# A change to a kernel

A Trainium2 kernel in raw Bass. Each change is traced through the code before it is run; then its result is given, and at the end why.

## The inputs

From the reference program:

~~~python
D_MODEL = 1024
BATCH = 1
SEQ = 1024
DEPTH = 1
GLA_HEADS = 4
GLA_DK = 64
GLA_DV = 128
GLA_GATE_RANK = 16
GLA_GATE_TAU = 16.0
GLA_CHUNK = 64
DIFF_HEADS = 4
DIFF_DH = 64
DIFF_DV = 2 * DIFF_DH
ROPE_THETA = 500000.0
ROPE_DIM = DIFF_DH // 4
Q_BLOCK = 128
NEG_INF = -1e30
GLA_QK_W = GLA_HEADS * GLA_DK
GLA_V_W = GLA_HEADS * GLA_DV
DIFF_QK_W = DIFF_HEADS * 2 * DIFF_DH
DIFF_V_W = DIFF_HEADS * DIFF_DV
IN_SIZES = (GLA_QK_W, GLA_QK_W, GLA_V_W, GLA_V_W, GLA_GATE_RANK,
            DIFF_QK_W, DIFF_QK_W, DIFF_V_W, D_MODEL, D_MODEL)
D_IN = sum(IN_SIZES)
N_GROUPS = 4
EXPERTS_PER_GROUP = 8
N_EXPERTS = N_GROUPS * EXPERTS_PER_GROUP
TOP_K = 2
D_EXPERT = 512
MOE_BLOCK = 128
NORM_EPS = 1e-6
N_MOD = 6
kernel_name = "hybrid_gla_diffattn_hmoe_block"
~~~

The reference program's inputs, by name, type and shape:

~~~text
x: float32 [1, 1024, 1024]
c: float32 [1, 1024]
positions: int32 [1, 1024]
ada_w: float32 [1, 1024, 6144]
ada_b: float32 [1, 6144]
norm1_g: float32 [1, 1024]
norm2_g: float32 [1, 1024]
w_in: float32 [1, 1024, 5136]
gla_alpha_up: float32 [1, 16, 256]
gla_alpha_b: float32 [1, 256]
gla_out_g: float32 [1, 128]
diff_q_g: float32 [1, 64]
diff_k_g: float32 [1, 64]
diff_lq1: float32 [1, 64]
diff_lk1: float32 [1, 64]
diff_lq2: float32 [1, 64]
diff_lk2: float32 [1, 64]
diff_out_g: float32 [1, 128]
w_branch_a: float32 [1, 512, 1024]
w_branch_b: float32 [1, 512, 1024]
w_out: float32 [1, 1024, 1024]
router_group_w: float32 [1, 1024, 4]
router_group_b: float32 [1, 4]
router_expert_w: float32 [1, 1024, 32]
router_expert_b: float32 [1, 32]
expert_w1: float32 [1, 32, 1024, 512]
expert_w3: float32 [1, 32, 1024, 512]
expert_w2: float32 [1, 32, 512, 1024]
~~~

## The kernel

This version passes the check below. Parts that the changes do not touch are left out, as marked.

~~~python
from contextlib import ExitStack
import numpy as np
import concourse.bass as bass
from concourse import mybir
ALU = mybir.AluOpType
ACT = mybir.ActivationFunctionType
AX = mybir.AxisListType
F32 = mybir.dt.float32
BF16 = mybir.dt.bfloat16
I32 = mybir.dt.int32
U32 = mybir.dt.uint32
ds = bass.ds
P = 128
T = 1024
D = 1024
NT = T // P
KT = D // P
NH = 4
DK = 64
DV = 128
HW = NH * DV
# ... lines 22 to 27 left out
EPS = 1e-6
# ... lines 29 to 38 left out
O_DQ, O_DK, O_DV, O_GA, O_GB = 1552, 2064, 2576, 3088, 4112
# ... lines 40 to 43 left out
PI = 3.14159
SEMS = """
c_ld early_ld small_ld fills_done consts_done mask0 ada_ld0 ada_ld1 ada_ld2 ada_ld3 ada_done
cact_e cact_1 rows_tr rows_cols mod1_ps mod1_done rope_step rope_arg rope_sin
lam_p lam_e lam_done
x_ld0 x_ld1 x_sq x_sd x_rs x_norm x_tr h_evd h_eva
w_ld proj_mm proj_free
# ... lines 51 to 61 stand in the diff
w13_ld0 w13_ld1 w2_ld0 w2_ld1 tig_ready tis_ready xg_ld0 xg_ld1 m_tr m_evd m_eva m1_mm m_silu m_hh m2_tr m_hhT m2_mm m_wt m_y sc_done0 sc_done1
ovf_ready
""".split()
N_EARLY = 9
N_SMALL = 14
def build(nc, io, out):
    with ExitStack() as ctx:
# ... lines 69 to 73 left out
        gw_ld, w13_ld, w2_ld, xg_ld = ([s["gw_ld0"], s["gw_ld1"]], [s["w13_ld0"], s["w13_ld1"]],
# ... lines 75 to 79 left out
        PS = ctx.enter_context(nc.psum_tensor("PS", [P, 8, 512], F32))
        def bank(b, n=1):
            return PS[:, b:b + n, :].rearrange("p b n -> p (b n)")
        R1 = sb("R1", [P, 12288])
        HT = sb("HT", [P, 8192])
        R2 = sb("R2", [P, 8192])
        R3 = sb("R3", [P, 8192])
        R4 = sb("R4", [P, 8192])
        WK = sb("WK", [P, 4096])
# ... lines 89 to 117 left out
        sso = sb("sso", [P, 2, NT * NH])
        xstat = sso[:, 1, 0:2 * NT].rearrange("p (x t) -> p x t", x=2)
# ... lines 120 to 130 left out
        cnt, extra, ovb, delta, ovf_f = (R2[:, 3584 + 32 * j:3616 + 32 * j] for j in range(5))
        ovf_f = ovf_f[:, 0:MAXOV + 1]
        rt_d = rt_tile("rt_dm", 2, NT)
        wide = R2[:, 0:2048].rearrange("p (x t n) -> p x t n", x=8, t=NT)
# ... lines 135 to 140 left out
        tab_fill = R2[:, 6144:6144 + 2 * (NBLK + 1)].bitcast(I32).rearrange("p (b c) -> p b c", c=2)
        ang = R2[:, 6272:6528].rearrange("p (x n) -> p x n", x=4)
        iota_i = R2[:, 6592:6624].bitcast(I32)
        pos_i = R2[:, 6624:6656].bitcast(I32)
        onesb = R4[:, 7168:7232].bitcast(BF16)
        before = R4[:, 7232:7296].bitcast(BF16)
        angi = R2[:, 6528:6592].bitcast(I32)
        lq = R2[:, 6656:6912].rearrange("p (x n) -> p x n", x=4)
        rows = R2[0:20, 6912:7040]
        sincos = R2[:, 7040:7168].rearrange("p (x t f) -> p x t f", x=2, t=NT)
        ssqk = WK[:, 768:896]
        rqk = WK[:, 896:1024].rearrange("p (t c) -> p t c", t=NT)
        tab = R2[:, 7680:7680 + 2 * NBLK].bitcast(I32).rearrange("p (b c) -> p b c", c=2)
        choice_b = R2[:, 3072:3072 + (2 * NT + 1) * NE // 2].bitcast(BF16).rearrange("p (t n) -> p t n", n=NE)
        U = R1[:, :].rearrange("p (t n) -> p t n", t=NT)
        hT = HT[:, :].rearrange("p (k t) -> p k t", k=KT)
        acc = R2[:, 0:6144].rearrange("p (g n) -> p g n", g=3)
        aw = [R4[:, 2048 * i:2048 * (i + 1)] for i in range(4)]
        wring = R3[:, :].rearrange("p (r k n) -> p r k n", r=2, k=KT)
        x_all = R1[:, 0:8192].rearrange("p (t n) -> p t n", t=NT)
        ropeb = WK[:, 0:768]
        junk = [WK[:, 2048 + 1024 * i:2048 + 1024 * (i + 1)] for i in range(2)]
        qT = R2[:, 0:4096].rearrange("p (h t) -> p h t", h=NH)
        kT = R2[:, 4096:8192].rearrange("p (h t) -> p h t", h=NH)
        qs, ks = R4[:, 0:1024], R4[:, 1024:2048]
        E = R4[:, 2048:6144].rearrange("p (u c n) -> p u c n", u=2, c=2)
        attn = [R4[:, 6144 + 1024 * i:6144 + 1024 * (i + 1)] for i in range(2)]
        attnT = [WK[:, 1024 * i:1024 * (i + 1)] for i in range(2)]
        oaT = R4[:, 0:4096].rearrange("p (h t) -> p h t", h=NH)
        obT = R4[:, 4096:8192].rearrange("p (h t) -> p h t", h=NH)
        alrT = WK[0:RANK + 1, 2048:3072]
        gv_tmp = R2[:, 4096:8192].rearrange("p (t n) -> p t n", t=NT)
        o_att = R2[:, 0:4096].rearrange("p (h t d) -> p h t d", h=NH, t=NT)
        sp = R4[:, 1024:3072]
        G, EB, ENB, EKD = (R2[:, 2048 * i:2048 * (i + 1)].rearrange("p (t n) -> p t n", t=NT)
                           for i in range(4))
        gl = [WK[:, 0:2304], R4[:, 0:2304]]
        qin, kin, kdc, vcp = ([g[:, 0:256] for g in gl], [g[:, 256:512] for g in gl],
                              [g[:, 512:768] for g in gl], [g[:, 768:1280] for g in gl])
        qkT = [g[:, 1280:1792].rearrange("p (x t) -> p x t", x=4) for g in gl]
        attS = [g[:, 1792:2304].rearrange("p (h t) -> p h t", h=4) for g in gl]
        S_in = [R4[:, 2304 + 256 * i:2560 + 256 * i].rearrange("p (h v) -> p h v", h=2) for i in range(2)]
# ... lines 183 to 188 stand in the diff
        ms = [R4[:, 6144 + 1024 * i:7168 + 1024 * i].rearrange("p (k t) -> p k t", k=KT) for i in range(2)]
        xn = [WK[:, 1024 * i:1024 * (i + 1)] for i in range(2)]
        h2T = [WK[:, 2048 + 1024 * i:3072 + 1024 * i].rearrange("p (k t) -> p k t", k=KT) for i in range(2)]
        earlier = R4[:, 6144:7168].rearrange("p (x y) -> p x y", y=NE)
        w13 = [HT[:, :].rearrange("p (w k n) -> p w k n", w=2, k=KT),
               R3[:, :].rearrange("p (w k n) -> p w k n", w=2, k=KT)]
        w2b = [R1[:, 8192:12288].rearrange("p (k n) -> p k n", k=4),
               R4[:, 0:4096].rearrange("p (k n) -> p k n", k=4)]
        xg = [R2[:, 1024 * i:1024 * (i + 1)] for i in range(2)]
        xT = [R2[:, 2048 + 1024 * i:3072 + 1024 * i].rearrange("p (k t) -> p k t", k=KT) for i in range(2)]
        yb = [R2[:, 4096 + 1024 * i:5120 + 1024 * i] for i in range(2)]
        sg, hh = R2[:, 6144:6656], R2[:, 6656:7168]
        hhT = R2[:, 7168:7680].rearrange("p (k t) -> p k t", k=4)
        zrow = R2[:, 7168:8192]
        w_in_v = io["w_in"].rearrange("(k p) n -> p k n", p=P)
        ada_v = io["ada_w"].rearrange("(p j) n -> p j n", j=KT)
        x_v = io["x"].rearrange("(t p) n -> t p n", p=P)
        out_v = out.rearrange("(t p) n -> t p n", p=P)
        xn_v = xn_rows.rearrange("(t p) n -> t p n", p=P)
        w1_v = io["expert_w1"].rearrange("e (k p) n -> e p k n", p=P)
        w3_v = io["expert_w3"].rearrange("e (k p) n -> e p k n", p=P)
        w2_v = io["expert_w2"].rearrange("e (k p) n -> e p k n", p=P)
        tab_v = slot_tab.rearrange("(b p) c -> p b c", p=P)
        def vec(name):
            return io[name].rearrange("(a n) -> a n", a=1)
# ... lines 214 to 222 left out
        def _(sp_):
            e = sp_
            n_small = {"early_ld": 0, "small_ld": 0}
            def small(dst, src, loaded="small_ld"):
                n_small[loaded] += 1
                e.dma_start(dst, src, allow_slow_non_contiguous=True).then_inc(s[loaded], 16)
            def load_ada(g, j, dynamic):
                if dynamic or g * KT + j >= 4:
                    e.wait_ge(s["ada_done"], g * KT + j - 3)
                e.dma_start(aw[j % 4], ada_v[:, j, ds(g * 2048, 2048)]).then_inc(ada_ld[j % 4], 16)
            e.dma_start(cact[:, 0, :], io["c"].rearrange("(p j) -> p j", j=KT)).then_inc(s["c_ld"], 16)
# ... lines 234 to 236 left out
            small(rows[0:8, :], io["norm1_g"].rearrange("(k p) -> k p", p=P), "early_ld")
            small(rows[8:16, :], io["norm2_g"].rearrange("(k p) -> k p", p=P), "early_ld")
# ... lines 239 to 249 left out
            e.dma_start(wring[:, 0], w_in_v[:, :, O_DQ:O_DQ + HW]).then_inc(s["w_ld"], 16)
            small(pos[:, :], io["positions"].rearrange("(t p) -> p t", p=P))
            small(gpre[:, 0, :], io["diff_q_g"][0:ROPE].partition_broadcast(P))
            small(gpre[:, 1, :], io["diff_k_g"][0:ROPE].partition_broadcast(P))
            for j, nm in enumerate(("diff_lq1", "diff_lk1", "diff_lq2", "diff_lk2")):
                small(lq[:, j, :], io[nm].partition_broadcast(P))
            small(rbias[:, 0:NG], io["router_group_b"].partition_broadcast(P))
            small(rbias[:, NG:NR], io["router_expert_b"].partition_broadcast(P))
            small(wr[:, :, 0:NG], io["router_group_w"].rearrange("(k p) n -> p k n", p=P))
            small(wr[:, :, NG:NR], io["router_expert_w"].rearrange("(k p) n -> p k n", p=P))
            small(aup[0:RANK, :], io["gla_alpha_up"])
            small(aup[RANK:RANK + 1, :], vec("gla_alpha_b"))
            small(wlr, w_in_v[:, :, O_GLR:O_GLR + RANK])
            assert n_small == {"early_ld": N_EARLY, "small_ld": N_SMALL}
            e.wait_ge(s["w_ld"], 16)
            e.dma_start(wring[:, 1], w_in_v[:, :, O_DK:O_DK + HW]).then_inc(s["w_ld"], 16)
            with e.Fori(1, 3) as g:
                for j in range(KT):
                    load_ada(g, j, True)
            e.wait_ge(s["consts_done"], 1)
            for u in range(2):
                e.dma_start(out_v[NT + u], zrow).then_inc(s["pad_st"], 16)
                e.dma_start(xn_v[NT + u], zrow).then_inc(s["pad_st"], 16)
            e.dma_start(tab_v, tab_fill[:, 0:NBLK, :]).then_inc(s["pad_st"], 16)
            for n, off in ((2, O_DV), (3, O_GQK), (4, O_GR), (5, O_GV)):
# ... lines 275 to 291 stand in the diff
            e.dma_start(w2b[0], w2_v[0]).then_inc(w2_ld[0], 16)
            e.wait_ge(s["g_mm"], 2 * KT)
            e.wait_ge(s["g_free"], 4 + 2 * KT)
            for u in range(2):
                e.dma_start(xh[u], x_v[u]).then_inc(xh_ld[u], 16)
            e.dma_start(w13[0][:, 0], w1_v[0]).then_inc(w13_ld[0], 16)
# ... lines 298 to 306 left out
            with e.Fori(0, NT // 2 - 1) as i:
# ... lines 308 to 324 left out
            with e.Fori(1, EPG) as i:
# ... lines 326 to 330 left out
            with e.If(n_ov > 0):
                with e.Fori(0, n_ov) as j:
                    ex = e.value_load(ovf[0:1, ds(j, 1)], min_val=0, max_val=NE - 1)
# ... lines 334 to 342 left out
        def _(e):
            e.memset(rows, 1.0)
            e.memset(aup, 0.0).then_inc(s["fills_done"], 1)
            e.memset(R2[:, 0:6144], 0.0).then_inc(s["fills_done"], 1)
# ... lines 347 to 386 left out
            e.memset(WK[0:32, 2048:3072], 1.0).then_inc(s["alr_ones"], 1)
# ... lines 388 to 390 left out
            e.wait_ge(s["obT_done"], NT)
# ... lines 392 to 395 left out
            with e.Fori(0, NT // 2) as i:
                for u in range(2):
                    t = 2 * i + u
                    wait_apart(e, (s["gla_o"], t + 1))
                    e.tensor_copy(vcp[u], U[:, t, 1024:1536]).then_inc(s["gla_vcopy"], 1)
            e.wait_ge(s["g_free"], 4 + 2 * KT)
            with e.Fori(0, NT // 2) as i:
                for u in range(2):
                    t = 2 * i + u
                    wait_apart(e, (s["mo_mm"], t + 1))
                    e.tensor_copy(ms[u], mT[:, :, ds(t * P, P)]).then_inc(s["ms_ready"], 1)
# ... lines 407 to 428 left out
            def gather(n, u):
                wait_apart(e, (s["m_tr"], n + 1))
                e.tensor_copy(tig[:, u, :], tab[:, ds(n, 1), 0:1].rearrange("p b c -> p (b c)")).then_inc(s["tig_ready"], 1)
# ... lines 432 to 434 left out
            def scatter(n, u, k):
                if not isinstance(k, int) or k > 0:
                    wait_apart(e, (sc_done[u], 16 * k))
                e.tensor_copy(tis[:, u, :], tab[:, ds(n, 1), 0:1].rearrange("p b c -> p (b c)")).then_inc(s["tis_ready"], 1)
                wait_apart(e, (s["tis_ready"], n + 1), (s["m_y"], n + 2))
                e.indirect_dma_start(out, bass.IndirectOffsetOnAxis(tis[:, u, :], 0), yb[u], None,
                                     compute_op=ALU.add).then_inc(sc_done[u], 16)
# ... lines 442 to 462 left out
        def _(e):
            def mm(o, l, r, a=True, z=True):
                return nc.tensor.matmul(o, l, r, start=a, stop=z)
# ... lines 466 to 483 left out
            def project(n):
                e.wait_ge(s["w_ld"], 16 * (n + 1))
                for t in range(NT):
                    e.wait_ge(s["proj_free"], n * NT + t + 1)
# ... lines 488 to 490 left out
                    last.then_inc(s["proj_mm"], 1)
# ... lines 492 to 494 left out
            e.wait_ge(s["proj_free"], 4 + 3 * NT)
# ... lines 496 to 503 left out
            for t in range(NT):
# ... lines 505 to 508 left out
                for h in range(2 * NH):
                    last = nc.tensor.transpose(bank(4 + 2 * (t % 2) + h // NH)[:, (h % NH) * P:(h % NH + 1) * P],
                                               U[:, t, h * P:(h + 1) * P], ident[:, :])
                last.then_inc(s["qk_tr"], 1)
            e.wait_ge(s["mods_col"], 1)
            def glr(i):
                half = i // 4
                if i == 4:
                    e.wait_ge(s["glr_done"], 1)
                for k in (2 * (i % 4), 2 * (i % 4) + 1):
                    last = mm(bank(7)[0:RANK, :], wlr[:, k, :], hT[:, k, half * 512:(half + 1) * 512],
# ... lines 520 to 522 left out
            def section_tile(n, i):
                e.wait_ge(s["w_ld"], 16 * (n + 1))
                e.wait_ge(s["proj_free"], 4 + n * NT + i)
                for k in range(KT):
                    last = mm(bank(7), hT[:, k, i * P:(i + 1) * P], wring[:, n % 2, k, :], k == 0, k == KT - 1)
                last.then_inc(s["proj_mm"], 1)
            def attend(h, between):
                def scores(i):
# ... lines 531 to 534 left out
                    for b in range((n + 511) // 512):
                        w = min(512, n - 512 * b)
                        diag = 512 * b + w == n
                        for c in range(2):
                            mm(bank(2 * c + b)[:, 0:w], qs[c * DK:(c + 1) * DK, i * P:(i + 1) * P],
                               ks[c * DK:(c + 1) * DK, 512 * b:512 * b + w], True, not diag)
                    for c in range(2):
                        last = mm(bank(2 * c + i // 4)[:, (i % 4) * P:(i % 4 + 1) * P],
# ... lines 543 to 551 left out
                def weigh(i):
                    e.wait_ge(s["aT_done"], h * NT + i + 2)
                    e.wait_ge(s["att_o_done"], h * NT + i + 2)
                    for j in range(i + 1):
                        last = mm(bank(6)[:, 0:DV], attnT[i % 2][:, j * P:(j + 1) * P],
                                  U[:, j, ds(1024 + h * DV, DV)], j == 0, j == i)
# ... lines 558 to 564 left out
                    if i >= 1:
                        weigh(i - 1)
                weigh(NT - 1)
            attend(0, glr)
            e.wait_ge(s["glr_done"], 2)
            with e.Fori(1, NH) as h:
                attend(h, lambda i: section_tile(h + 2, i))
# ... lines 572 to 577 stand in the diff
                    e.wait_ge(s["obT_done"], t - 1)
                for h in range(NH):
                    last = nc.tensor.transpose(bank(4 + t % 2)[:, h * P:(h + 1) * P], o_att[:, h, t, :], ident[:, :])
# ... lines 581 to 586 stand in the diff
                last = mm(bank(4 + b), suf[:, :], sp[:, 512 * b:512 * (b + 1)])
            last.then_inc(s["cum_mm"], 1)
            e.wait_ge(s["eb_done"], 1)
            for t in range(NT):
                for pr in range(2):
                    last = mm(bank(7)[:, t * 4 + pr * 2:t * 4 + pr * 2 + 2],
                              sp[:, t * 256 + pr * P:t * 256 + (pr + 1) * P], blk[:, 0:P:CH])
            last.then_inc(s["dec_mm"], 1)
            def gla_o(t, u):
                e.wait_ge(s["gla_attS"], t + 1)
                e.wait_ge(s["gla_mid"], t + 1)
                e.wait_ge(s["gla_o_done"], t + 1)
                for hd in range(NH):
                    r0, pr = DK * (hd % 2), hd // 2
                    o = bank(5 + hd % 2)[:, pr * DV:(pr + 1) * DV]
                    mm(o, attS[u][:, hd, :], vcp[u][:, hd * DV:(hd + 1) * DV], True, False)
                    mm(o[0:CH, :], qkT[u][r0:r0 + DK, pr, 0:CH], S_in[u][r0:r0 + DK, pr, :], False, True)
                    last = mm(o[CH:P, :], qkT[u][r0:r0 + DK, pr, CH:P], S_mid[u][r0:r0 + DK, pr, :], False, True)
                last.then_inc(s["gla_o"], 1)
            def gla_first(t, u):
                e.wait_ge(s["gla_in"], t + 1)
                e.wait_ge(s["gla_qkT"], t + 1)
                for x in range(4):
                    src = (qin, kin)[x // 2][u][:, (x % 2) * P:(x % 2 + 1) * P]
                    last = nc.tensor.transpose(bank(0)[:, x * P:(x + 1) * P], src, ident[:, :])
                last.then_inc(s["gla_tr"], 1)
                wait_apart(e, (s["gla_vcopy"], t + 1), (s["gla_out_state"], t + 1))
                for c in range(2):
                    for hd in range(NH):
                        r0, pr = DK * (hd % 2), hd // 2
                        last = mm(bank(3 + c)[r0:r0 + DK, pr * DV:(pr + 1) * DV],
                                  kdc[u][c * CH:(c + 1) * CH, hd * DK:(hd + 1) * DK],
                                  vcp[u][c * CH:(c + 1) * CH, hd * DV:(hd + 1) * DV])
                last.then_inc(s["gla_sc"], 1)
            def gla_att(t, u):
                e.wait_ge(s["gla_qkT"], t + 2)
                for hd in range(NH):
                    r0, pr = DK * (hd % 2), hd // 2
# ... lines 625 to 656 stand in the diff
                        e.wait_ge(s["g_free"], 2 * (2 * i + u) + half + 3)
                        tok = slice(half * 512, (half + 1) * 512)
                        for b, (k0, nk, src) in enumerate(((0, 8, hT), (8, 8, hT), (16, 4, oaT), (20, 4, obT))):
                            for k in range(nk):
                                last = mm(bank(4 * half + b), gw[u][:, k0 + k, :], src[:, k, tok],
                                          k == 0, k == nk - 1)
                        last.then_inc(s["g_mm"], 1)
            e.wait_ge(s["wout_ld"], 16)
            e.wait_ge(s["g_free"], 4 + 2 * KT)
            def out_proj(t, u):
                e.wait_ge(s["ms_ready"], t + 1)
                e.wait_ge(s["mo_gated"], t + 1)
                for half in range(2):
                    for k in range(KT):
                        last = mm(bank(2 * u + half), ms[u][:, k, :], wout[:, k, half * 512:(half + 1) * 512],
# ... lines 672 to 681 left out
            def route(t, u):
# ... lines 683 to 685 left out
                for k in range(KT):
                    last = mm(bank(6)[:, 0:NR], h2T[u][:, k, :], wr[:, k, :], k == 0, k == KT - 1)
                last.then_inc(s["rt_mm"], 1)
            out_proj(0, 0)
            with e.Fori(0, NT // 2 - 1) as i:
# ... lines 691 to 701 left out
            mm(bank(0)[:, 0:NT * NE], before, choice_b[:, 0:NT, :].rearrange("p t e -> p (t e)"), True, False)
            mm(bank(0)[:, 0:NT * NE], onesb, choice_b[:, NT:2 * NT, :].rearrange("p t e -> p (t e)"), False, True)
            mm(bank(1)[:, 0:NE], onesb, choice_b[:, 2 * NT, :]).then_inc(s["rt_rank_mm"], 1)
# ... lines 705 to 712 left out
            def up(n, u, k):
# ... lines 714 to 717 left out
                for w in range(2):
                    for j in range(KT):
                        last = mm(bank(2 + w), xT[u][:, j, :], w13[u][:, w, j, :], j == 0, j == KT - 1)
# ... lines 721 to 762 left out
        def _(e):
            def act(o, i, f, **kw):
                return nc.scalar.activation(o, i, f, **kw)
            for sem, n in ((s["h_eva"], 2), (s["proj_free"], 4), (s["exp_done"], 1), (s["aT_done"], 1), (s["gla_qkT"], 1),
# ... lines 767 to 770 left out
            act(cact[:, 1, :], cact[:, 0, :], ACT.Exp, scale=-1.0).then_inc(s["cact_e"], 1)
            for g in range(2):
# ... lines 773 to 780 left out
                act(xstat[:, 1, 4 * g:4 * g + 4], xstat[:, 0, 4 * g:4 * g + 4], ACT.Sqrt, scale=1.0 / D,
                    bias=EPS).then_inc(s["x_sd"], 1)
            e.wait_ge(s["mod1_done"], 1)
            for t in range(NT):
                e.wait_ge(s["x_tr"], t + 1)
                for k in range(4):
                    last = act(hT[:, 4 + k, t * P:(t + 1) * P], bank(5 + 2 * (t % 2))[:, k * P:(k + 1) * P], ACT.Identity,
                               scale=A1[:, 4 + k:5 + k], bias=S1[:, 4 + k:5 + k])
# ... lines 789 to 794 left out
            def read_section(n, col):
                for t in range(NT):
                    e.wait_ge(s["proj_mm"], n * NT + t + 1)
                    act(U[:, t, ds(col, HW)], bank(t % 4), ACT.Copy).then_inc(s["proj_free"], 1)
            with e.Fori(0, 2) as n:
                read_section(n, n * HW)
            with e.Fori(0, NT // 2) as i:
                for u in range(2):
                    t = 2 * i + u
                    e.wait_ge(s["proj_free"], 4 + NT + t + 1)
                    e.wait_ge(s["qk_sum"], t + 1)
                    act(junk[u], U[:, t, 0:1024], ACT.Square).then_inc(s["qk_sq"], 1)
            e.wait_ge(s["qk_sum"], 2 + NT)
            act(ssqk, ssqk, ACT.Sqrt, scale=1.0 / DK, bias=EPS).then_inc(s["qk_sd"], 1)
            read_section(2, 2 * HW)
# ... lines 810 to 813 left out
            for t in range(NT):
                e.wait_ge(s["qk_tr"], t + 1)
                act(qT[:, :, t * P:(t + 1) * P], bank(4 + 2 * (t % 2)).rearrange("p (h t) -> p h t", h=NH),
                    ACT.Copy, scale=gcols[:, 16:17]).then_inc(s["qT_done"], 1)
            def attend(h, between):
                def exps(i):
                    e.wait_ge(s["nmax_ready"], h * NT + i + 1)
                    e.wait_ge(s["att_a"], h * NT + i + 1)
                    for c in range(2):
                        last = act(E[:, i % 2, c, 0:(i + 1) * P], bank(2 * c, 2)[:, 0:(i + 1) * P], ACT.Exp,
                                   scale=DK ** -0.5, bias=att_nm[:, i % 2, c:c + 1],
# ... lines 825 to 839 left out
            def section_read(n, i, dst):
                e.wait_ge(s["proj_mm"], n * NT + i + 1)
                act(dst, bank(7), ACT.Copy).then_inc(s["proj_free"], 1)
            def ob_square(h, i, unused):
                return act(unused[:, DV * i:DV * (i + 1)], qT[:, ds(h, 1), i * P:(i + 1) * P].rearrange("p o d -> p (o d)"),
                           ACT.Square, accum_out=sso[:, 0, ds(h * NT + i, 1)])
            def section_and_square(h, i, dst):
                section_read(h + 2, i, dst)
                e.wait_ge(s["att_o_done"], h * NT + i - NT + 3)
                ob_square(h - 1, i, junk[1])
            attend(0, glr_read)
            with e.Fori(1, NH - 1) as h:
                attend(h, lambda i: section_and_square(h, i, U[:, i, ds(1024 - 512 * h, HW)]))
            attend(NH - 1, lambda i: section_and_square(NH - 1, i, gv_tmp[:, i, :]))
            e.wait_ge(s["att_o_done"], 2 + NH * NT)
            for i in range(NT):
# ... lines 856 to 868 stand in the diff
                    ACT.Copy, scale=gcols[:, 19:20]).then_inc(s["obT_done"], 1)
            e.wait_ge(s["cum_mm"], 1)
            e.wait_ge(s["gv_moved"], 1)
            act(R2[:, 6144:8192], bank(4, 4), ACT.Exp).then_inc(s["eb_done"], 1)
            act(R2[:, 2048:4096], bank(0, 4), ACT.Exp).then_inc(s["eb_done"], 1)
            act(R2[:, 4096:6144], bank(0, 4), ACT.Exp, scale=-1.0).then_inc(s["eb_done"], 1)
            e.wait_ge(s["dec_mm"], 1)
            act(dec[:, :], bank(7)[:, 0:4 * NT], ACT.Exp).then_inc(s["dec_done"], 1)
            def gla_read(t, u):
                e.wait_ge(s["gla_tr"], t + 1)
                e.wait_ge(s["gla_o"], t + 1)
                act(qkT[u].rearrange("p x t -> p (x t)"), bank(0), ACT.Copy).then_inc(s["gla_qkT"], 1)
            def gla_out(t):
                e.wait_ge(s["gla_o"], t + 3)
                for par in range(2):
# ... lines 884 to 891 stand in the diff
            gla_read(NT - 1, 1)
            gla_out(NT - 2)
            gla_out(NT - 1)
            e.wait_ge(s["gla_o_done"], 1 + NT)
# ... lines 896 to 910 stand in the diff
                    act(sig[:, 2 * half, :], bank(4 * half), ACT.Sigmoid)
                    act(sig[:, 2 * half + 1, :], bank(4 * half + 1), ACT.Sigmoid).then_inc(s["g_sig"], 1)
            with e.Fori(0, NT // 2) as i:
                for u in range(2):
                    t = 2 * i + u
                    e.wait_ge(s["x1_ready"], t + 1)
                    e.wait_ge(s["rt_mm"], t + 1)
                    act(h2T[u].rearrange("p k t -> p (k t)"), xh[u], ACT.Square,
                        accum_out=stat[:, 2, u:u + 1]).then_inc(s["x1_sq"], 1)
                    e.wait_ge(s["x1_sq"], t + 1)
                    act(stat[:, 3, u:u + 1], stat[:, 2, u:u + 1], ACT.Sqrt, scale=1.0 / D, bias=EPS).then_inc(s["x1_sd"], 1)
                    e.wait_ge(s["x1_rs"], t + 1)
                    act(xn[u], xh[u], ACT.Copy, scale=stat[:, 2, u:u + 1]).then_inc(s["xn2_ready"], 1)
                    e.wait_ge(s["h2_tr"], t + 3)
                    for k in range(4):
                        last = act(h2T[u][:, 4 + k, :], bank(5)[:, k * P:(k + 1) * P], ACT.Identity,
                                   scale=A2[:, 4 + k:5 + k], bias=S2[:, 4 + k:5 + k])
# ... lines 928 to 932 left out
            def rows_read(n, u):
                e.wait_ge(s["m_tr"], n + 3)
                for k in range(4):
                    last = act(xT[u][:, 4 + k, :], bank(1)[:, k * P:(k + 1) * P], ACT.Identity,
                               scale=A2[:, 4 + k:5 + k], bias=S2[:, 4 + k:5 + k])
# ... lines 938 to 949 left out
            with e.Fori(0, NE // 2 - 1) as i:
# ... lines 951 to 960 left out
            with e.If(n_ov > 0):
                with e.Fori(0, n_ov) as j:
# ... lines 963 to 966 left out
        def _(e):
            v = nc.vector
            def tt(o, a, b, op):
                return v.tensor_tensor(o, a, b, op)
# ... lines 971 to 978 left out
            for sem, n in ((s["h_evd"], 2), (s["qk_sum"], 2), (s["att_a"], 2), (s["att_o"], 2), (s["att_tr"], 2), (s["att_o_done"], 2),
# ... lines 980 to 985 left out
            tsc(cact[:, 2, :], cact[:, 1, :], 1.0, ALU.add).then_inc(s["cact_1"], 1)
            e.wait_ge(s["cact_1"], 1)
            v.reciprocal(cact[:, 1, :], cact[:, 2, :]).then_inc(s["cact_1"], 1)
            e.wait_ge(s["cact_1"], 2)
            tt(cact[:, 3, :], cact[:, 0, :], cact[:, 1, :], ALU.mult).then_inc(s["cact_1"], 1)
# ... lines 991 to 993 left out
            def ada(g, j):
# ... lines 995 to 997 left out
                stt(acc[:, g, :], aw[j % 4], cact[:, 3, j:j + 1], acc[:, g, :], ALU.mult, ALU.add).then_inc(s["ada_done"], 1)
# ... lines 999 to 1003 left out
            def normalise(g):
                e.wait_ge(s["x_sd"], g + 1)
                v.reciprocal(xstat[:, 0, 4 * g:4 * g + 4], xstat[:, 1, 4 * g:4 * g + 4]).then_inc(s["x_rs"], 1)
# ... lines 1007 to 1018 left out
            stt(A1[:, :], bank(1)[:, KT:2 * KT], 1.0, gcols[:, 0:KT], ALU.add, ALU.mult).then_inc(s["mod1_done"], 1)
# ... lines 1020 to 1027 left out
            for j in range(2):
                last = v.tensor_tensor_reduce(out=junk[1][:, j * DK:(j + 1) * DK], in0=lq[:, 2 * j, :], in1=lq[:, 2 * j + 1, :],
                                              scale=1.0, scalar=0.0, op0=ALU.mult, op1=ALU.add,
# ... lines 1031 to 1033 left out
            tt(lam[:, 5:6], lam[:, 3:4], lam[:, 2:3], ALU.subtract).then_inc(s["lam_done"], 1)
            e.wait_ge(s["lam_done"], 1)
            tsc(lam[:, 4:5], lam[:, 5:6], -LAMBDA_INIT, ALU.add).then_inc(s["lam_done"], 1)
# ... lines 1037 to 1062 left out
            with e.Fori(0, NT // 2) as i:
                for u in range(2):
                    t = 2 * i + u
                    e.wait_ge(s["qk_sq"], t + 1)
                    v.tensor_reduce(ssqk[:, ds(t * 16, 16)], junk[u].rearrange("p (c d) -> p c d", d=DK),
                                    AX.X, ALU.add).then_inc(s["qk_sum"], 1)
            e.wait_ge(s["qk_sd"], 1)
            v.reciprocal(rqk.rearrange("p t c -> p (t c)"), ssqk).then_inc(s["qk_rs"], 1)
# ... lines 1071 to 1075 left out
            with e.Fori(0, NT) as t:
                qk = U[:, t, 0:1024].rearrange("p (c d) -> p c d", d=DK)
                tt(qk, qk, spread(rqk[:, t, :].rearrange("p (c o) -> p c o", o=1), [P, 16, DK]), ALU.mult).then_inc(s["qk_scaled"], 1)
                e.wait_ge(s["qk_scaled"], t + 1)
                tt(pre.rearrange("p (x h d) -> p x h d", x=2, h=8),
                   U[:, t, 0:1024].rearrange("p (x h d) -> p x h d", x=2, h=8)[:, :, :, 0:ROPE],
# ... lines 1082 to 1084 left out
                for o, a, b in zip(prod, (x1, x2, x2, x1), (cos, sin, cos, sin)):
                    last = tt(o, a, b, ALU.mult)
                last.then_inc(s["rope_prod"], 1)
                e.wait_ge(s["rope_prod"], t + 1)
                tt(qk[:, :, 0:HALF], prod[0], prod[1], ALU.subtract)
                tt(qk[:, :, HALF:ROPE], prod[2], prod[3], ALU.add).then_inc(s["rope_done"], 1)
            e.wait_ge(s["mods_ps"], 1)
            v.tensor_copy(S2[:, :], bank(0)[:, 0:KT])
            stt(A2[:, :], bank(0)[:, KT:2 * KT], 1.0, gcols[:, KT:2 * KT], ALU.add, ALU.mult).then_inc(s["mods_col"], 1)
            e.wait_ge(s["pad_st"], 80)
            for t in range(NT):
                e.wait_ge(s["qk_tr"], t + 1)
                tsc(kT[:, :, t * P:(t + 1) * P], bank(5 + 2 * (t % 2)).rearrange("p (h t) -> p h t", h=NH),
# ... lines 1098 to 1100 left out
            with e.Fori(0, NH) as h:
# ... lines 1102 to 1106 left out
                def combine(i):
                    n = (i + 1) * P
                    e.wait_ge(s["exp_done"], h * NT + i + 2)
                    e.wait_ge(s["att_o_done"], h * NT + i + 1)
                    v.reciprocal(att_rc[:, i % 2, 0:2], att_sum[:, i % 2, :]).then_inc(s["att_r"], 1)
# ... lines 1112 to 1116 left out
                    stt(attn[i % 2][:, 0:n], E[:, i % 2, 1, 0:n], att_rc[:, i % 2, 2:3], E[:, i % 2, 0, 0:n],
                        ALU.mult, ALU.add).then_inc(s["att_a"], 1)
                def finish(i):
                    e.wait_ge(s["att_o"], h * NT + i + 3)
                    tsc(qT[:, ds(h, 1), i * P:(i + 1) * P].rearrange("p o d -> p (o d)"), bank(6)[:, 0:DV], att_rc[:, i % 2, 0:1], ALU.mult).then_inc(s["att_o_done"], 1)
                row_max(0)
                for i in range(NT):
                    if i + 1 < NT:
                        row_max(i + 1)
                    combine(i)
                    if i >= 1:
                        finish(i - 1)
# ... lines 1129 to 1137 stand in the diff
            e.wait_ge(s["z_step"], 3)
            stt(sp, bank(0, 4), 0.0, sp, ALU.min, ALU.subtract).then_inc(s["g_done"], 1)
            e.wait_ge(s["dec_done"], 1)
            e.wait_ge(s["gla_zero"], 1)
            def gla_scale(t, u):
                e.wait_ge(s["gla_sc"], t + 1)
                stt(qin[u], U[:, t, 512:768], DK ** -0.5, EB[:, t, :], ALU.mult, ALU.mult)
                tt(kin[u], U[:, t, 768:1024], ENB[:, t, :], ALU.mult)
                tt(kdc[u], U[:, t, 768:1024], EKD[:, t, :], ALU.mult).then_inc(s["gla_in"], 1)
            def gla_state(t, u):
                v.tensor_copy(dcur[:, u, :], dec[:, ds(t * 4, 4)]).then_inc(s["gla_dec"], 1)
                e.wait_ge(s["gla_dec"], t + 1)
                e.wait_ge(s["gla_sc"], t + 3)
                e.wait_ge(s["gla_out_state"], t + 1)
                for pr in range(2):
                    last = stt(S_mid[u][:, pr, :], S_in[u][:, pr, :], dcur[:, u, 2 * pr:2 * pr + 1],
                               bank(3)[:, pr * DV:(pr + 1) * DV], ALU.mult, ALU.add)
# ... lines 1155 to 1157 left out
                for pr in range(2):
                    last = stt(S_in[1 - u][:, pr, :], S_mid[u][:, pr, :], dcur[:, u, 2 * pr + 1:2 * pr + 2],
                               bank(4)[:, pr * DV:(pr + 1) * DV], ALU.mult, ALU.add)
                last.then_inc(s["gla_out_state"], 1)
            def gla_mask(t, u):
                wait_apart(e, (s["gla_att"], t + 1))
                for hd in range(NH):
                    last = v.copy_predicated(attS[u][:, hd, :], tri[:, :].bitcast(U32),
                                             bank(1 + hd % 2)[:, (hd // 2) * P:(hd // 2 + 1) * P])
                last.then_inc(s["gla_attS"], 1)
            gla_scale(0, 0)
            with e.Fori(0, NT // 2 - 1) as i:
# ... lines 1170 to 1172 left out
                    gla_state(t, u)
                    gla_mask(t, u)
            gla_scale(NT - 1, 1)
            for t in (NT - 2, NT - 1):
                gla_state(t, t % 2)
                gla_mask(t, t % 2)
# ... lines 1179 to 1189 stand in the diff
                tt(o, o, spread(sso[:, 1, ds(t * NH, NH)].rearrange("p (c o) -> p c o", o=1), [P, NH, DV]), ALU.mult).then_inc(s["oa_n1"], 1)
# ... lines 1191 to 1200 stand in the diff
                    e.wait_ge(s["g_prod"], n + 1)
                    tt(mT[:, f, half * 512:(half + 1) * 512], sig[:, 2 * half, :], sig[:, 2 * half + 1, :], ALU.add).then_inc(s["g_free"], 1)
            with e.Fori(0, NT // 2) as i:
                for u in range(2):
                    t = 2 * i + u
                    e.wait_ge(s["mo_mm"], t + 3)
                    e.wait_ge(xn_st[u], 16 * (i + 1))
                    e.wait_ge(s["h2_tr"], t + 1)
                    tt(xn[u], bank(2 * u, 2), gate[:, 0, :], ALU.mult).then_inc(s["mo_gated"], 1)
                    e.wait_ge(s["mo_gated"], t + 3)
                    e.wait_ge(xh_ld[u], 16 * (i + 1))
                    tt(xh[u], xh[u], xn[u], ALU.add).then_inc(s["x1_ready"], 1)
                    e.wait_ge(s["x1_sd"], t + 1)
                    v.reciprocal(stat[:, 2, u:u + 1], stat[:, 3, u:u + 1]).then_inc(s["x1_rs"], 1)
                    e.wait_ge(s["h2_tr"], t + 3)
                    for k in range(4):
                        last = tsc(h2T[u][:, k, :], bank(4)[:, k * P:(k + 1) * P],
                                   A2[:, k:k + 1], ALU.mult, S2[:, k:k + 1], ALU.add)
                    last.then_inc(s["h2_evd"], 1)
                    e.wait_ge(s["rt_mm"], t + 3)
                    tt(logits[:, t, :], bank(6)[:, 0:NR], rbias[:, :], ALU.add).then_inc(s["rt_done"], 1)
# ... lines 1222 to 1228 left out
            def first_max(x, n, m, eq, ids, oh):
                rt(v.tensor_reduce(m, x, AX.X, ALU.max))
                rt(tt(eq, x, over(m, n), ALU.is_equal))
                ids_b = spread(iota_e[:, 0:n].rearrange("p (o e) -> p o e", o=1), [P, NT, n])
                rt(stt(eq, eq, -float(NE), ids_b, ALU.mult, ALU.add))
                rt(v.tensor_reduce(ids, eq, AX.X, ALU.min))
                rt(tt(oh, eq, over(ids, n), ALU.is_equal))
# ... lines 1236 to 1239 left out
            tt(rt_gd, lg, over(gm, NG), ALU.subtract).then_inc(s["rt_diff"], 1)
            e.wait_ge(s["rt_exp"], 1)
            rt(v.tensor_reduce(gsum, rt_gd, AX.X, ALU.add))
            rt(v.reciprocal(p_top, gsum))
            rt(tsc(oh_g, oh_g, -1.0, ALU.add, -NEG, ALU.mult))
            rt(tt(le.rearrange("p t (g x) -> p t g x", g=NG), le.rearrange("p t (g x) -> p t g x", g=NG),
                  spread(oh_g.rearrange("p t (g o) -> p t g o", o=1), [P, NT, NG, EPG]), ALU.add))
            first_max(le, NE, m1, eq_e, ids, oh1)
            rt(stt(le, oh1, 2 * NEG, le, ALU.mult, ALU.add))
            first_max(le, NE, m2, eq_e, ids, oh2)
            tt(rt_d[:, 0, :], m2, m1, ALU.subtract).then_inc(s["rt_diff"], 1)
            rt(tt(choice_b[:, 0:NT, :], oh1, oh2, ALU.add))
            rt(v.memset(choice_b[:, NT, :], 0.0))
            for t in range(NT):
                rt(tt(choice_b[:, NT + 1 + t, :], choice_b[:, NT + t, :], choice_b[:, t, :], ALU.add))
            e.sem_inc(s["rt_m"], 1)
            e.wait_ge(s["rt_exp"], 2)
            rt(tsc(gsum, rt_d[:, 1, :], 1.0, ALU.add))
            rt(v.reciprocal(gsum, gsum))
            wts = pack[:, :, :, :].bitcast(F32)
            rt(tt(gsum, gsum, p_top, ALU.mult))
            rt(v.tensor_copy(wts[:, 0, :, 1], gsum))
            rt(tt(wts[:, 1, :, 1], gsum, rt_d[:, 1, :], ALU.mult))
            e.wait_ge(s["rt_rank_mm"], 1)
            rt(v.tensor_copy(cnt, bank(1)[:, 0:NE]))
            big = R2[:, 4096:4096 + NE * NE]
# ... lines 1266 to 1300 left out
            def hidden(n):
                e.wait_ge(s["m_silu"], n + 1)
                e.wait_ge(s["m2_tr"], n + 1)
                tt(hh, sg, bank(3), ALU.mult).then_inc(s["m_hh"], 1)
            def weighted(n, u):
                v.tensor_copy(wt[:, u:u + 1], tab[:, ds(n, 1), 1:2].rearrange("p b c -> p (b c)").bitcast(F32)).then_inc(s["m_wt"], 1)
# ... lines 1307 to 1333 left out
def kernel(**inputs):
# ... lines 1335 to 1337 left out
    arrays, io = {}, {}
    for name in _INS:
        a = np.ascontiguousarray(inputs[name])[0]
        arrays[f"in_{name}"] = a
        io[name] = nc.dram_tensor(f"in_{name}", a.shape, mybir.dt.from_np(a.dtype), kind="ExternalInput").ap()
# ... lines 1343 to 1346 left out
~~~

## The check

Each version is built for the chip and then run in the instruction-level simulator with its race detector on. The run must end, and the outputs must be finite and agree with the reference within bounds. A version can fail by a data race, a semaphore race, a deadlock, NaN or inf, wrong values, a read of memory that it has not written, or a refusal by the build. The simulator fills memory that was never written with NaN and refuses most reads of bytes that still belong to an earlier tile. The race detector takes semaphore waits and drains, with what follows from them, as order. Queue order serves between TensorE's matmuls and transposes, except in the row-tile case below; on another engine it does not order a compute instruction's write after an earlier compute instruction's read, whatever the distance. It also counts as data races, when nothing orders them, two engines on one PSUM bank and 32-partition quadrant, reads included; two matmuls from different row tiles of one tiling mode into one bank and quadrant; and two Pool instructions in which different Q7 cores both read or both write the same 16 partitions, the cores being counted from each operand's start partition. A wait on an engine's compute instruction covers its earlier compute instructions. Most reads of SBUF or PSUM bytes last written under another tensor's name are refused, padding included.

## Change 1, to the kernel above

~~~diff
--- before.py
+++ after.py
@@ -51,11 +51,11 @@
 qk_sq qk_sum qk_sd qk_rs qk_scaled rope_in rope_prod rope_done
 mods_ps mods_col gates_done qk_tr qT_done kT_done
 head_staged scores_ready max_ready nmax_ready exp_done att_r att_nr att_a att_tr aT_done att_o att_o_done
-ob_sq ob_sd ob_rs ob_norm ob_tr obT_done
+out_sd out_rs ob_sq ob_norm ob_tr obT_done
 alr_ones glr_mm glr_done gv_moved z_mm z_step g_done cum_mm dec_mm eb_done dec_done
 gla_zero gla_dec gla_in gla_vcopy gla_tr gla_qkT gla_att gla_attS gla_sc gla_mid gla_out_state gla_o gla_o_done
-oa_sq oa_sum oa_sd oa_rs oa_n1 oa_silu oa_norm oa_tr oaT_done
-gw_ld0 gw_ld1 g_mm g_sig g_prod g_free
+oa_sq oa_sum oa_n1 oa_silu oa_norm oa_tr oaT_done
+gw_ld0 gw_ld1 early_mm early_sig g_mm g_sig g_prod g_free
 wout_ld xh_ld0 xh_ld1 ms_ready mo_mm mo_gated x1_ready x1_sq x1_sd x1_rs xn2_ready x1_st0 x1_st1 xn_st0 xn_st1 h2_tr h2_evd h2_eva rt_mm rt_done
 rt_step rt_diff rt_exp rt_m rt_rank_mm rt_dest
 pad_st slot_dma
@@ -183,6 +183,9 @@
         S_mid = [R4[:, 2816 + 256 * i:3072 + 256 * i].rearrange("p (h v) -> p h v", h=2) for i in range(2)]
         gw = [R3[:, 3072 * i:3072 * (i + 1)].rearrange("p (k n) -> p k n", k=24) for i in range(2)]
         sig = R3[:, 6144:8192].rearrange("p (x n) -> p x n", x=4)
+        early = [[[sig[:, 2 * half + x, :] for half in range(2)] for x in range(2)],
+                 [[WK[:, 2304 + 512 * half:2816 + 512 * half] for half in range(2)],
+                  [R2[:, 512 * half:512 * (half + 1)] for half in range(2)]]]
         mT = R2[:, :].rearrange("p (k t) -> p k t", k=KT)
         wout = R1[:, 0:8192].rearrange("p (k n) -> p k n", k=KT)
         xh = [R4[:, 4096 + 1024 * i:5120 + 1024 * i] for i in range(2)]
@@ -275,17 +278,21 @@
                 e.wait_ge(s["w_ld"], 16 * n)
                 e.wait_ge(s["proj_mm"], NT * (n - 1))
                 e.dma_start(wring[:, n % 2], w_in_v[:, :, off:off + HW]).then_inc(s["w_ld"], 16)
+            def load_gw(u, f):
+                for k0, nk, src in ((0, 8, w_in_v[:, :, ds(O_GA + f * P, P)]),
+                                    (8, 8, w_in_v[:, :, ds(O_GB + f * P, P)]),
+                                    (16, 4, io["w_branch_a"].rearrange("(k p) n -> p k n", p=P)[:, :, ds(f * P, P)]),
+                                    (20, 4, io["w_branch_b"].rearrange("(k p) n -> p k n", p=P)[:, :, ds(f * P, P)])):
+                    e.dma_start(gw[u][:, k0:k0 + nk, :], src).then_inc(gw_ld[u], 16)
             e.wait_ge(s["w_ld"], 16 * 6)
+            e.wait_ge(s["proj_mm"], NT * 5)
+            load_gw(0, 0)
             e.wait_ge(s["proj_mm"], NT * 6)
-            with e.Fori(0, KT // 2) as i:
-                for u in range(2):
-                    f = 2 * i + u
-                    e.wait_ge(s["g_free"], 2 * f + 2)
-                    for k0, nk, src in ((0, 8, w_in_v[:, :, ds(O_GA + f * P, P)]),
-                                        (8, 8, w_in_v[:, :, ds(O_GB + f * P, P)]),
-                                        (16, 4, io["w_branch_a"].rearrange("(k p) n -> p k n", p=P)[:, :, ds(f * P, P)]),
-                                        (20, 4, io["w_branch_b"].rearrange("(k p) n -> p k n", p=P)[:, :, ds(f * P, P)])):
-                        e.dma_start(gw[u][:, k0:k0 + nk, :], src).then_inc(gw_ld[u], 16)
+            load_gw(1, 1)
+            with e.Fori(1, KT // 2) as i:
+                for u in range(2):
+                    e.wait_ge(s["g_free"], 2 * (2 * i + u) + 2)
+                    load_gw(u, 2 * i + u)
             e.wait_ge(s["oa_norm"], NT)
             e.wait_ge(s["oa_tr"], NT)
             e.dma_start(wout, io["w_out"].rearrange("(k p) n -> p k n", p=P)).then_inc(s["wout_ld"], 16)
@@ -572,6 +579,13 @@
             for t in range(NT):
                 last = mm(bank(0, 4)[:, t * 256:(t + 1) * 256], alrT[:, t * P:(t + 1) * P], aup)
             last.then_inc(s["z_mm"], 1)
+            def early_gate(f, x, half, b):
+                e.wait_ge(gw_ld[f], 64)
+                for k in range(KT):
+                    last = mm(bank(b), gw[f][:, 8 * x + k, :], hT[:, k, ds(half * 512, 512)], k == 0, k == KT - 1)
+                last.then_inc(s["early_mm"], 1)
+            early_gate(0, 0, 0, 6)
+            early_gate(0, 1, 0, 7)
             for t in range(NT):
                 e.wait_ge(s["ob_norm"], t + 1)
                 if t >= 2:
@@ -581,6 +595,7 @@
                 last.then_inc(s["ob_tr"], 1)
             e.wait_ge(s["g_done"], 1)
             e.wait_ge(s["obT_done"], NT)
+            e.wait_ge(s["early_sig"], 2)
             for b in range(4):
                 mm(bank(b), tri[:, :], sp[:, 512 * b:512 * (b + 1)])
             for b in range(4):
@@ -625,32 +640,54 @@
                     last = mm(bank(1 + hd % 2)[:, pr * P:(pr + 1) * P], qkT[u][r0:r0 + DK, 2 + pr, :],
                               qkT[u][r0:r0 + DK, pr, :])
                 last.then_inc(s["gla_att"], 1)
+            early_gate(0, 0, 1, 6)
             e.wait_ge(s["dec_done"], 1)
             e.wait_ge(s["gla_zero"], 1)
             gla_first(0, 0)
+            early_gate(0, 1, 1, 7)
             gla_att(0, 0)
-            with e.Fori(0, NT // 2 - 1) as i:
+            e.wait_ge(s["early_sig"], 3)
+            def gla_pair(i, gates):
                 for u in range(2):
                     t = 2 * i + u
                     gla_first(t + 1, 1 - u)
+                    if gates:
+                        e.wait_ge(s["early_sig"], t + 4)
+                        early_gate(1, u, i, 7)
                     gla_o(t, u)
                     gla_att(t + 1, 1 - u)
+            with e.Fori(0, 2) as i:
+                gla_pair(i, True)
+            with e.Fori(2, NT // 2 - 1) as i:
+                gla_pair(i, False)
             gla_first(NT - 1, 1)
             gla_o(NT - 2, 0)
             gla_att(NT - 1, 1)
             gla_o(NT - 1, 1)
+            def early_branch(f, half, src, k0, b):
+                for k in range(4):
+                    last = mm(bank(b), gw[f][:, k0 + k, :], src[:, k, half * 512:(half + 1) * 512], k == 0, k == 3)
+                return last
+            e.wait_ge(s["gla_attS"], NT)
+            e.wait_ge(s["gla_out_state"], 1 + NT)
+            e.wait_ge(s["early_sig"], 8)
+            e.wait_ge(s["gla_o_done"], 1 + NT)
+            for f in (1, 0):
+                for half in range(2):
+                    early_branch(f, half, obT, 20, 4 * half + 3 - 2 * f)
             for t in range(NT):
                 e.wait_ge(s["oa_norm"], t + 1)
-                if t == 0:
-                    e.wait_ge(s["gla_o_done"], 1 + NT)
                 if t >= 2:
                     e.wait_ge(s["oaT_done"], t - 1)
                 for h in range(NH):
-                    last = nc.tensor.transpose(bank(t % 2)[:, h * P:(h + 1) * P],
+                    last = nc.tensor.transpose(bank(4 * (t % 2))[:, h * P:(h + 1) * P],
                                                U[:, t, 1024 + h * P:1024 + (h + 1) * P], ident[:, :])
                 last.then_inc(s["oa_tr"], 1)
             e.wait_ge(s["oaT_done"], NT)
-            with e.Fori(0, KT // 2) as i:
+            for f in (1, 0):
+                for half in range(2):
+                    early_branch(f, half, oaT, 16, 4 * half + 2 - 2 * f).then_inc(s["g_mm"], 1)
+            with e.Fori(1, KT // 2) as i:
                 for u in range(2):
                     e.wait_ge(gw_ld[u], 64 * (i + 1))
                     for half in range(2):
@@ -856,13 +893,18 @@
                 last = ob_square(NH - 1, i, attn[0])
             last.then_inc(s["ob_sq"], 1)
             e.wait_ge(s["ob_sq"], 1)
-            act(sso[:, 0, :], sso[:, 0, :], ACT.Sqrt, scale=1.0 / DV, bias=EPS).then_inc(s["ob_sd"], 1)
+            act(sso[:, 0, :], sso[:, 0, :], ACT.Sqrt, scale=1.0 / DV, bias=EPS).then_inc(s["out_sd"], 1)
             e.wait_ge(s["z_mm"], 1)
             act(sp, bank(0, 4), ACT.Abs).then_inc(s["z_step"], 1)
             e.wait_ge(s["z_step"], 1)
             act(sp, sp, ACT.Exp, scale=-1.0).then_inc(s["z_step"], 1)
             e.wait_ge(s["z_step"], 2)
             act(sp, sp, ACT.Ln, bias=1.0).then_inc(s["z_step"], 1)
+            def early_sigmoid(n, dst, b):
+                e.wait_ge(s["early_mm"], n + 1)
+                act(dst, bank(b), ACT.Sigmoid).then_inc(s["early_sig"], 1)
+            early_sigmoid(0, early[0][0][0], 6)
+            early_sigmoid(1, early[0][1][0], 7)
             for t in range(NT):
                 e.wait_ge(s["ob_tr"], t + 1)
                 act(obT[:, :, t * P:(t + 1) * P], bank(4 + t % 2).rearrange("p (h t) -> p h t", h=NH),
@@ -884,8 +926,15 @@
                     last = act(U[:, t, 1024:1536].rearrange("p (x y v) -> p x y v", x=2, y=2)[:, :, par, :],
                                bank(5 + par)[:, 0:256].rearrange("p (x v) -> p x v", x=2), ACT.Copy)
                 last.then_inc(s["gla_o_done"], 1)
+            early_sigmoid(2, early[0][0][1], 6)
             gla_read(0, 0)
-            with e.Fori(0, NT // 2 - 1) as i:
+            early_sigmoid(3, early[0][1][1], 7)
+            with e.Fori(0, 2) as i:
+                for u in range(2):
+                    gla_read(2 * i + u + 1, 1 - u)
+                    early_sigmoid(2 * i + u + 4, (WK[:, ds(2304 + 512 * i, 512)], R2[:, ds(512 * i, 512)])[u], 7)
+                    gla_out(2 * i + u)
+            with e.Fori(2, NT // 2 - 1) as i:
                 for u in range(2):
                     gla_read(2 * i + u + 1, 1 - u)
                     gla_out(2 * i + u)
@@ -896,15 +945,15 @@
             with e.Fori(0, NT // 2) as i:
                 for u in range(2):
                     e.wait_ge(s["oa_sum"], 2 * i + u + 1)
-                    act(junk[u][:, 0:HW], U[:, 2 * i + u, 1024:1536], ACT.Square).then_inc(s["oa_sq"], 1)
+                    act(R4[:, HW * u:HW * (u + 1)], U[:, 2 * i + u, 1024:1536], ACT.Square).then_inc(s["oa_sq"], 1)
             e.wait_ge(s["oa_sum"], 2 + NT)
-            act(sso[:, 1, :], sso[:, 1, :], ACT.Sqrt, scale=1.0 / DV, bias=EPS).then_inc(s["oa_sd"], 1)
+            act(sso[:, 1, :], sso[:, 1, :], ACT.Sqrt, scale=1.0 / DV, bias=EPS).then_inc(s["out_sd"], 1)
             act(U[:, :, 0:HW], U[:, :, 0:HW], ACT.Silu).then_inc(s["oa_silu"], 1)
             for t in range(NT):
                 e.wait_ge(s["oa_tr"], t + 1)
-                act(oaT[:, :, t * P:(t + 1) * P], bank(t % 2).rearrange("p (h t) -> p h t", h=NH),
+                act(oaT[:, :, t * P:(t + 1) * P], bank(4 * (t % 2)).rearrange("p (h t) -> p h t", h=NH),
                     ACT.Copy, scale=gcols[:, 18:19]).then_inc(s["oaT_done"], 1)
-            with e.Fori(0, 2 * KT, 2) as n:
+            with e.Fori(4, 2 * KT, 2) as n:
                 for half in range(2):
                     e.wait_ge(s["g_mm"], n + half + 1)
                     e.wait_ge(s["g_free"], n + half + 3)
@@ -1129,9 +1178,9 @@
                 finish(NT - 1)
             e.wait_ge(s["proj_free"], 4 + 6 * NT)
             v.tensor_copy(U[:, :, 1024:1536], gv_tmp).then_inc(s["gv_moved"], 1)
-            e.wait_ge(s["ob_sd"], 1)
-            v.reciprocal(sso[:, 0, :], sso[:, 0, :]).then_inc(s["ob_rs"], 1)
-            e.wait_ge(s["ob_rs"], 1)
+            e.wait_ge(s["out_sd"], 1)
+            v.reciprocal(sso[:, 0, :], sso[:, 0, :]).then_inc(s["out_rs"], 1)
+            e.wait_ge(s["out_rs"], 1)
             rs = sso[:, 0, :].rearrange("p (h t o) -> p h t o", h=NH, o=1)
             for t in range(NT):
                 tt(o_att[:, :, t, :], o_att[:, :, t, :], spread(rs[:, :, t, :], [P, NH, DV]), ALU.mult).then_inc(s["ob_norm"], 1)
@@ -1179,11 +1228,11 @@
             with e.Fori(0, NT // 2) as i:
                 for u in range(2):
                     e.wait_ge(s["oa_sq"], 2 * i + u + 1)
-                    v.tensor_reduce(sso[:, 1, ds((2 * i + u) * NH, NH)], junk[u][:, 0:HW].rearrange("p (c d) -> p c d", d=DV),
+                    v.tensor_reduce(sso[:, 1, ds((2 * i + u) * NH, NH)], R4[:, HW * u:HW * (u + 1)].rearrange("p (c d) -> p c d", d=DV),
                                     AX.X, ALU.add).then_inc(s["oa_sum"], 1)
-            e.wait_ge(s["oa_sd"], 1)
-            v.reciprocal(sso[:, 1, :], sso[:, 1, :]).then_inc(s["oa_rs"], 1)
-            e.wait_ge(s["oa_rs"], 1)
+            e.wait_ge(s["out_sd"], 2)
+            v.reciprocal(sso[:, 1, :], sso[:, 1, :]).then_inc(s["out_rs"], 1)
+            e.wait_ge(s["out_rs"], 2)
             e.wait_ge(s["oa_silu"], 1)
             with e.Fori(0, NT) as t:
                 o = U[:, t, 1024:1536].rearrange("p (c d) -> p c d", d=DV)
@@ -1191,10 +1240,18 @@
                 e.wait_ge(s["oa_n1"], t + 1)
                 tt(U[:, t, 1024:1536], U[:, t, 1024:1536], U[:, t, 0:HW], ALU.mult).then_inc(s["oa_norm"], 1)
             e.wait_ge(s["oaT_done"], NT)
-            with e.Fori(0, KT) as f:
+            e.wait_ge(s["early_sig"], 8)
+            for n, (f, half) in enumerate(((1, 0), (1, 1), (0, 0), (0, 1))):
+                e.wait_ge(s["g_mm"], n + 1)
+                ga, gb = early[f][0][half], early[f][1][half]
+                tt(ga, ga, bank(4 * half + 2 - 2 * f), ALU.mult)
+                tt(gb, gb, bank(4 * half + 3 - 2 * f), ALU.mult).then_inc(s["g_prod"], 1)
+                e.wait_ge(s["g_prod"], n + 1)
+                tt(mT[:, f, half * 512:(half + 1) * 512], ga, gb, ALU.add).then_inc(s["g_free"], 1)
+            with e.Fori(2, KT) as f:
                 for half in range(2):
                     n = 2 * f + half
-                    e.wait_ge(s["g_sig"], n + 1)
+                    e.wait_ge(s["g_sig"], n - 3)
                     for x in range(2):
                         last = tt(sig[:, 2 * half + x, :], sig[:, 2 * half + x, :], bank(4 * half + 2 + x), ALU.mult)
                     last.then_inc(s["g_prod"], 1)
~~~

### Trace

1. The diff in order.
- Semaphores: `ob_sd/ob_rs/oa_sd/oa_rs` fold into `out_sd`, `out_rs`; `early_mm`, `early_sig` are new.
- Views: `early` lies on `sig` (R3 6144:8192), WK 2304:3328 and R2 0:1024.
- SP: `load_gw`; f=0 is loaded after `proj_mm` NT*5, f=1 after NT*6, the rest under `g_free`.
- PE after `z_mm`: `early_gate` into banks 6 and 7, then a wait for `early_sig` 2 before the cumulative matmuls.
- PE GLA part: further gates into banks 6 and 7, `gla_pair`, branch matmuls, `oa` transposes moved to banks 0 and 4, main loop from i=1.
- ACT: early sigmoids, squares into R4 0:1024, gate loop from n=4.
- DVE: merged semaphores, reduction from R4, four early products in order (1,0),(1,1),(0,0),(0,1), then f from 2.

2. Merged semaphores. ACT makes `out_sd` 1 for ob and 2 for oa; DVE waits 1, then 2. `out_rs` likewise, with both increments from DVE. Each counter has one producer in program order and distinct thresholds, so this closes.

3. First weights. `load_gw(0, 0)` writes R3 0:3072, which is in wring slot 0 (R3 0:4096). Sections 0, 2 and 4 use slot 0; section 4's last increment is `proj_mm` 40 = NT*5. gw[1] is R3 3072:6144, straddling both slots, and waits 48 for section 5. The first sigmoids write R3 6144:8192 in slot 1 after `early_mm`, which lies behind section 5 in PE order. Each load makes four DMAs of 16, matching `e.wait_ge(gw_ld[f], 64)`. These close.

4. First use of bank 6. Added PE lines: `early_gate(0, 0, 0, 6)`, whose only wait is `e.wait_ge(gw_ld[f], 64)`. Who touched bank 6 last? `weigh` writes `bank(6)[:, 0:DV]`, and DVE `finish(i)` reads it: `tsc(qT[...], bank(6)[:, 0:DV], ...)`, incrementing `att_o_done`. That counter starts at 2 in the DVE list.
PE waits `att_o_done >= h*NT+i+2` in `weigh(i)`. For h=0, i=0 this is 2, already met. For h=1, i=3 it is 13, after 11 finishes, so the preceding read is done. For the last one, h=3, i=7, it is 33, after 31 finishes. The 32nd, `finish(NT - 1)` of head 3, makes the value 34 and must itself wait for that last `weigh`.

5. Does something between that `weigh` and the new gate wait for 34? After `weigh(NT - 1)` come `attend(0, glr)`, the `glr_done` wait, and the Fori of `attend`; after its last trip the code goes directly to line 572, `for t in range(NT): last = mm(bank(0, 4)...)`, with `last.then_inc(s["z_mm"], 1)`. The hunk begins at 572 and numbering leaves no hidden line between the loop body and it. The z matmuls have no wait.
The gate's load comes from SP, which waits `w_ld` 96 and `proj_mm` 40; PE's section 4 ended in head 2's attention, so 40 says nothing about head 3's last finish. The previous protection was `e.wait_ge(s["ob_norm"], t + 1)`, which comes after DVE's finish in its queue, but this stands below the new gates.
Thus PE writes bank 6, all quadrants, while nothing orders DVE's read of bank 6 before it. The Trainium skill's PSUM page says that TensorE writing and VectorE reading one bank and quadrant at the same time is a collision that the hardware does not arbitrate. The detector counts it as a data race, and the overwrite of unread data is one too.

6. First use of bank 7. Section 5's last tile on PE waits `proj_free` 4+40+7 = 51, while ACT's last `section_read` makes it 52. The gate into bank 7 has no wait for 52. The last `weigh` waits `aT_done` 33, which may cover that read if ACT evacuates the last transpose after the section read; that ACT order is left out. This one stays open and does not matter beside bank 6.

7. Later gates. `early_gate(0, 0, 1, 6)` follows PE's existing `eb_done` 1 wait, and ACT's exp of banks 4 to 7 has then read bank 6. `early_gate(0, 1, 1, 7)` follows `dec_done`, so bank 7's decay read is over. `early_sig` 3 precedes `gla_o` on bank 6. In `gla_pair`, t=0 waits 4, t=1 waits 5, t=3 waits 7: each is the sigmoid of the previous gate in bank 7. ACT waits `early_mm` n+1 with n=4..7, in the same order. No cycle appears: for t=0, ACT's `gla_read(1)` needs `gla_tr` 2 from `gla_first(1)`, issued before the gate.

8. WK and R2 destinations. WK 2304:3328 lies above gl[0] (0:2304). It meets `alrT`, last read by z matmuls that precede `early_mm` in PE order, and `junk[1]` at 3072. R2 0:1024 was `o_att`, whose transposes precede `obT_done`. EB starts at 2048. The squares in R4 0:1024 come after the `gla_o_done` wait and are reduced before `oa_norm` lets transposes and then oaT writes begin. These close.

9. Reuse of gw[0] at the end. PE's final wait `4 + 2 * KT` against 2*KT increments puts the start of `g_free` at 4. Loading f=2 waits 2*2+2 = 6, met by the first two DVE products. Those are now f=1, halves 0 and 1, needing only `g_mm` 2. PE's f=0 oaT matmuls read `gw[0][:, 16:20]` and increment `g_mm` to 3 and 4, later. So SP may write gw[0] columns 16:20 while those matmuls read them; nothing orders the two. Slot 1's load waits 8, after all four, and closes. This is a second race, independent of step 5.

10. In-place mT. R2 0:512 is read as gb by the n=0 add and written by the n=2 add; between them `g_prod` 3 is waited, which covers earlier DVE instructions. This closes.

11. Weighing. Two unordered pairs follow from printed lines. The earlier is bank 6: the first early gate writes it with no wait covering head 3's last `finish`. The later is the DMA of f=2 into gw[0] against f=0's oaT matmuls. Both exist in the ordering graph whatever the timing, and no stall or unwritten read is met before them. The forecast is a data race, first on PSUM bank 6.

Verdict before the run: it fails with a data race (chance of passing: 4 in 100).

### Result

The version failed with a data race.

~~~text
PsumBankConflict: PSUM bank conflict (core 0): DVE READ(PS) and the earlier PE WRITE(PS) both use PSUM bank 6, partitions 0-31, and nothing orders them: the earlier instruction is PE instruction #1023 and engine DVE is only synchronized with PE instructions through #1013.
Prior Instruction I-1843 :  PE Matmult out=[dt.float32@PS_set+3072:[[4096, 128], [1, 512]]] in=[dt.float32@HT_set+1024:[[8192, 128], [1, 512]], dt.float32@R3_set+128:[[8192, 128], [1, 128]]] start_tensor_calc=False stop_tensor_calc=False tile_size=(128, 128) tile_position=(0, 0) 
Current Instruction I-4557 : DVE TensorScalarPtr out=[dt.float32@R2_set:R[DVE_tmp_4555][[8192, 128], [1, 128]]] in=[dt.float32@PS_set+3072:[[4096, 128], [1, 128]], dt.float32@att_rc_set+3:[[6, 128], [1, 1]]] op0=AluOpType.mult reverse0=False op1=AluOpType.bypass reverse1=False apply_transpose=False is_tensor_scalar_addr=False is_scalar_tensor_tensor=False is_tensor_tensor_scan=False negate_second_output=False  update:S[att_o_done]++1
~~~

## Trying a fix

Steps 4 and 5 found this: Matmult #1023 is `early_gate(0, 0, 0, 6)`; DVE's TensorScalarPtr is `finish(NT - 1)`, synchronized only through #1013. PE needs `att_o_done` 34. Bank 7 needs `proj_free` 52 (step 6), and the f=2 load needs `g_free` 8 (step 9).

~~~diff
--- before.py
+++ after.py
@@ -290,4 +290,5 @@
             e.wait_ge(s["proj_mm"], NT * 6)
             load_gw(1, 1)
+            e.wait_ge(s["g_free"], 8)
             with e.Fori(1, KT // 2) as i:
                 for u in range(2):
@@ -585,4 +586,6 @@
                     last = mm(bank(b), gw[f][:, 8 * x + k, :], hT[:, k, ds(half * 512, 512)], k == 0, k == KT - 1)
                 last.then_inc(s["early_mm"], 1)
+            e.wait_ge(s["att_o_done"], 2 + NH * NT)
+            e.wait_ge(s["proj_free"], 4 + 6 * NT)
             early_gate(0, 0, 0, 6)
             early_gate(0, 1, 0, 7)
~~~

The finish and last section read depend only on PE work already issued, so the two PE waits cannot form a cycle. `g_free` starts at 4 and four early products reach 8 using weights already loaded, so SP's wait is reachable and covers PE's last gw[0] read. Later thresholds of 8, 10 and up still match. The remaining risk is a fault in left-out lines, such as another use of WK 2304:3328 or R2 0:1024. Chance of passing: 86 in 100.

The patched version passed the check.

The check now passes with the three waits together, so the reported bank 6 pair is gone; the patched version was not run on a chip. The patch cures the fault and keeps every early gate. The `proj_free` wait is meant for the bank 7 gate, though it stands before the bank 6 gate; whether the bank 7 gate needs it rests on left-out ACT lines. No run tested the `proj_free` and `g_free` waits alone.

## Why change 1 failed

The check's text counts two engines on one bank and quadrant without order as a data race. Before the change, the next write to bank 6 stood behind PE's `ob_norm` and `obT_done` waits, and `ob_norm` follows the last finish in DVE's program.

The Trainium skill's PSUM page says the chip does not arbitrate such accesses and that colliding reads mostly get wrong data, so a chip run would be exposed too.

The trace in hindsight. No run shows any step to be wrong.

Steps 4 and 5 decided it, and the run confirms them.

Step 9's second fault was not reported, because the run stopped at bank 6. It follows from the printed lines, and the patched version closes it with `e.wait_ge(s["g_free"], 8)`, which holds the f=2 load until all four early products are done.

Step 6 left bank 7 open because it rested on left-out ACT lines. The patched version waits `e.wait_ge(s["proj_free"], 4 + 6 * NT)`, but no run shows whether that pair raced.

To carry over. When a matmul moves up into an idle PSUM bank, find the last read or write of that bank and quadrant by each other engine. Count whether a wait before the new write covers that access, through its own increment or one of a later compute instruction on that engine, since the loop's own waits may stop one short.
